# A change to a kernel

A Trainium2 kernel in Tile for eight cores. Each change is traced through the code before it is run; then its result is given, and at the end why.

## The inputs

From the reference program:

~~~python
D_MODEL = 2048
BATCH = 1
SEQ = 512
DEPTH = 1
HEAD_DIM = 64
ATTN_HEADS = 16
ATTN_KV_HEADS = 4
ATTN_GROUP = ATTN_HEADS // ATTN_KV_HEADS
ATTN_WIDTH = ATTN_HEADS * HEAD_DIM
KV_WIDTH = ATTN_KV_HEADS * HEAD_DIM
WINDOW = 128
BLOCK = 128
RWKV_HEADS = 16
RWKV_HEAD_SIZE = 64
RWKV_WIDTH = RWKV_HEADS * RWKV_HEAD_SIZE
DECAY_RANK = 64
ICLR_RANK = 64
VRES_RANK = 32
GATE_RANK = 160
SHIFT_WIDTH = 3 * RWKV_WIDTH + DECAY_RANK + ICLR_RANK + GATE_RANK
FFN_HIDDEN = -(-8 * D_MODEL // (3 * 256)) * 256
IN_SPLITS = (ATTN_WIDTH, KV_WIDTH, KV_WIDTH, SHIFT_WIDTH, D_MODEL, D_MODEL)
N_IN = sum(IN_SPLITS)
NORM_EPS = 1e-5
LNX_EPS = 64e-5
kernel_name = 'hybrid_swa_sink_alibi_rwkv7_gated_swiglu'
_drawn_inputs = setup_float32
def setup_float32(seed: int = 0) -> dict:
    key = jax.random.key(0)
    ks = jax.random.split(key, 32)
    L, D, C = DEPTH, D_MODEL, RWKV_WIDTH
    def nrm(k, shape, scale):
        return jax.random.normal(k, shape, jnp.float32) * scale
    def uni(k, shape, lo, hi):
        return jax.random.uniform(k, shape, jnp.float32, lo, hi)
    return {
        'x': nrm(ks[0], (BATCH, SEQ, D), 1.0),
        'norm_mix': 1.0 + nrm(ks[1], (L, D), 0.02),
        'norm_ffn': 1.0 + nrm(ks[2], (L, D), 0.02),
        'norm_final': 1.0 + nrm(ks[3], (D,), 0.02),
        'w_in': nrm(ks[4], (L, D, N_IN), D ** -0.5),
        'attn_sinks': nrm(ks[5], (L, ATTN_HEADS), 0.5),
        'tshift_mix': uni(ks[6], (L, SHIFT_WIDTH), 0.0, 1.0),
        'decay_up': nrm(ks[7], (L, DECAY_RANK, C), 0.1 * DECAY_RANK ** -0.5),
        'decay_bias': uni(ks[8], (L, C), -5.0, 1.0),
        'iclr_up': nrm(ks[9], (L, ICLR_RANK, C), 0.1 * ICLR_RANK ** -0.5),
        'iclr_bias': nrm(ks[10], (L, C), 0.1),
        'gate_up': nrm(ks[11], (L, GATE_RANK, C), GATE_RANK ** -0.5),
        'k_k': 0.85 + nrm(ks[12], (L, C), 0.05),
        'k_a': 1.0 + nrm(ks[13], (L, C), 0.05),
        'r_k': nrm(ks[14], (L, RWKV_HEADS, RWKV_HEAD_SIZE), 0.1),
        'lnx_w': 1.0 + nrm(ks[15], (L, C), 0.02),
        'lnx_b': nrm(ks[16], (L, C), 0.02),
        'vres_down': nrm(ks[17], (L - 1, D, VRES_RANK), D ** -0.5),
        'vres_mix': uni(ks[18], (L - 1, VRES_RANK), 0.0, 1.0),
        'vres_up': nrm(ks[19], (L - 1, VRES_RANK, C), VRES_RANK ** -0.5),
        'vres_bias': 1.0 + nrm(ks[20], (L - 1, C), 0.1),
        'w_branch_attn': nrm(ks[21], (L, ATTN_WIDTH, D), ATTN_WIDTH ** -0.5),
        'w_branch_rwkv': nrm(ks[22], (L, C, D), C ** -0.5),
        'w_out': nrm(ks[23], (L, D, D), D ** -0.5),
        'ffn_gate': nrm(ks[24], (L, D, FFN_HIDDEN), D ** -0.5),
        'ffn_up': nrm(ks[25], (L, D, FFN_HIDDEN), D ** -0.5),
        'ffn_down': nrm(ks[26], (L, FFN_HIDDEN, D), FFN_HIDDEN ** -0.5),
    }
def setup_float32(seed=0):
    import zlib
    import numpy as np
    out = dict(_drawn_inputs(seed))
    spreads = {}
    factors = {'norm_mix': 4.288,
     'norm_ffn': 13.488,
     'norm_final': 25.405,
     'attn_sinks': 154.244,
     'decay_up': 22.786,
     'iclr_up': 4.41,
     'iclr_bias': 4.307,
     'k_k': 45.403,
     'k_a': 3.442,
     'lnx_w': 64.0,
     'lnx_b': 64.0}
    for name, (base, spread) in spreads.items():
        noise = np.random.default_rng([zlib.crc32(name.encode()), seed]).standard_normal(out[name].shape)
        drawn = base * np.exp(spread * noise) if base else spread * noise
        out[name] = __import__('jax').numpy.asarray(drawn.astype(out[name].dtype))
    for name, factor in factors.items():
        out[name] = (out[name] * factor).astype(out[name].dtype)
    return out
def setup_inputs():
    return {k: jnp.asarray(v).astype(jnp.bfloat16) for k, v in setup_float32(0).items()}
~~~

## The kernel

This version passes the check below. Parts that the changes do not touch are left out, as marked.

~~~python
from collections import deque
from contextlib import ExitStack
import numpy as np
import concourse.bass as bass
import concourse.tile as tile
from concourse import mybir
AF = mybir.ActivationFunctionType
OP = mybir.AluOpType
AX = mybir.AxisListType
BF = mybir.dt.bfloat16
F32 = mybir.dt.float32
I16 = mybir.dt.int16
I32T = mybir.dt.int32
ALL = ("core_a", "core_b", "hbm")
T = 512
D = 2048
RG = [list(range(8))]
CDEC = float(np.exp(-0.5))
SQD = float(np.sqrt(2048.0))
def input_shard_spec():
    col = (None, None, ALL)
    vec = (None, ALL)
    return {
        "decay_up": col, "iclr_up": col, "gate_up": col,
        "decay_bias": vec, "iclr_bias": vec, "k_k": vec, "k_a": vec,
        "lnx_w": vec, "lnx_b": vec, "r_k": (None, ALL, None),
        "attn_sinks": vec,
        "w_branch_attn": col, "w_branch_rwkv": col, "w_out": col,
        "ffn_gate": col, "ffn_up": col, "ffn_down": (None, ALL, None),
    }
# ... lines 31 to 57 left out
def kernel(tc, ins, outs):
    nc = tc.nc
    V, S, G, PE = nc.vector, nc.scalar, nc.gpsimd, nc.tensor
# ... lines 61 to 66 left out
    fl_d = nc.inline_tensor((np.arange(8) > 0).astype(np.float32)[None, :], name="fld")
    pid = nc.sync.partition_id()
    pidv = nc.vector.partition_id()
    es = ExitStack()
    with es:
        cst = es.enter_context(tc.sbuf_pool(name="cst", bufs=1))
# ... lines 73 to 75 left out
        sbe = e1.enter_context(tc.sbuf_pool(name="sbe", bufs=1))
        sb = e1.enter_context(tc.sbuf_pool(name="sb", bufs=1))
# ... lines 78 to 82 left out
        ET = mybir.EngineType
# ... lines 84 to 86 left out
        def mmps(shape=(128, 512), dt=F32):
            return psm.tile(list(shape), dt, name="mm", tag="mm")
        def rwps(shape=(128, 512), dt=F32):
            return psr.tile(list(shape), dt, name="rw", tag="rw")
        def rsqrt(x, n, iters=2):
            y = tny.tile([128, n], F32, name="rq_y%d" % n)
            t_ = tny.tile([128, n], F32, name="rq_t%d" % n)
            V.tensor_scalar(y[:].bitcast(I32T), x[:].bitcast(I32T), -0.5, 1597463007.0, OP.mult, OP.add)
            for _ in range(iters):
                V.scalar_tensor_tensor(t_[:], y[:], -0.5, y[:], OP.mult, OP.mult)
                V.tensor_tensor(t_[:], t_[:], x[:], OP.mult)
                V.scalar_tensor_tensor(y[:], t_[:], 1.5, y[:], OP.add, OP.mult)
            return y
        def rsqrt1(x):
            y = tny.tile([128, 1], F32, name="rq_y1")
            t_ = tny.tile([128, 1], F32, name="rq_t1")
            xh = tny.tile([128, 1], F32, name="rq_h1")
            V.tensor_scalar(y[:].bitcast(I32T), x[:].bitcast(I32T), -0.5, 1597463007.0, OP.mult, OP.add)
            V.tensor_scalar(xh[:], x[:], -0.5, None, OP.mult)
            for _ in range(2):
                V.scalar_tensor_tensor(t_[:], y[:], xh[:], y[:], OP.mult, OP.mult)
                V.scalar_tensor_tensor(y[:], t_[:], 1.5, y[:], OP.add, OP.mult)
            return y
        win = ins["w_in"][0, :, :].rearrange("(k p) n -> p k n", p=128)
        cb = cst.tile([128, cb_np.shape[1]], BF, name="cb")
        hTq = [pj.tile([128, 8, 8, 66], BF, name="hT%d" % i) for i in range(2)]
        w_gb = pj.tile([128, 16, 256], BF, name="w_gb")
        w_ga = pj.tile([128, 16, 256], BF, name="w_ga")
        w_rkv = pj.tile([128, 3, 16, 128], BF, name="w_rkv")
        w_r, w_k, w_v = (w_rkv[:, j, :, :] for j in range(3))
        w_lr = pj.tile([128, 16, 288], BF, name="w_lr", tag="w_lr")
        nc.scalar.dma_start(out=cb[:, 0:128], in_=cb_d[:, 0:128])
        ngx = sb.tile([32, 128], BF, name="ngx")
        nc.scalar.dma_start(out=ngx[0:16, :], in_=ins["norm_mix"][0, :].rearrange("(k p) -> k p", p=128))
        x64 = sb.tile([128, 1024], BF, name="x64", tag="ya4")
        for h in range(2):
            nc.sync.dma_start(out=x64[64 * h:64 * h + 64, :], in_=ins["x"][0, bass.ds(pid * 64, 64), h * 1024:(h + 1) * 1024])
        prev = nc.sync.snap(((pid + 7) % 8) * 64 + 63)
        nc.sync.dma_start(out=ngx[16:32, :], in_=ins["x"][0, bass.ds(prev, 1), :].rearrange("a (k p) -> (a k) p", p=128))
        flag = sb.tile([128, 1], F32, name="flag")
        nc.sync.dma_start(out=flag[:], in_=fl_d[0, bass.ds(pid, 1)].partition_broadcast(128))
        f32c = cst.tile([128, f32_np.shape[1]], F32, name="f32c")
        nc.sync.dma_start(out=f32c[:, 514:578], in_=f32_d[:, 514:578])
        nc.sync.dma_start(out=w_lr[:], in_=win[:, :, 4608:4896])
        prw = sb.tile([16, 128], BF, name="prw")
        G.memset(prw[:], 0.0)
        ts_ = ins["tshift_mix"]
        nc.sync.dma_start(out=prw[3:5, :], in_=ts_[0, 3072:3328].rearrange("(a b) -> a b", a=2))
        nc.sync.dma_start(out=prw[5:6, 0:32], in_=ts_[0:1, 3328:3360])
        for j in range(3):
            nc.sync.dma_start(out=prw[j:j + 1, :], in_=ts_[0:1, bass.ds(pid * 128 + j * 1024, 128)])
        for j, n in ((6, "decay_bias"), (7, "iclr_bias"), (8, "k_k"), (9, "k_a"), (11, "lnx_w"), (12, "lnx_b")):
            nc.sync.dma_start(out=prw[j:j + 1, :], in_=ins[n][0:1, :])
        nc.sync.dma_start(out=prw[10:11, :], in_=ins["r_k"][0:1, :, :].rearrange("a h n -> a (h n)"))
        nc.sync.dma_start(out=prw[13:15, :], in_=ins["norm_ffn"][0, bass.ds(pid * 256, 256)].rearrange("(m p) -> m p", p=128))
        nc.sync.dma_start(out=w_k, in_=win[:, :, bass.ds(pid * 128 + 2560, 128)])
        dup_up = cst.tile([128, 128], BF, name="dup_up")
        nc.sync.dma_start(out=dup_up[0:64, :], in_=ins["decay_up"][0, :, :])
        nc.sync.dma_start(out=dup_up[64:128, :], in_=ins["iclr_up"][0, :, :])
        gup = cst.tile([128, 2, 128], BF, name="gup")
        nc.sync.dma_start(out=gup[:, 0, :], in_=ins["gate_up"][0, 0:128, :])
        nc.sync.dma_start(out=gup[0:32, 1, :], in_=ins["gate_up"][0, 128:160, :])
        warm = sb.tile([128, T], BF, name="warm")
        V.memset(warm[:], 0.0)
        RS = sb.tile([128, T], F32, name="RS")
        onef = sb.tile([128, 128], F32, name="onef")
        V.memset(onef[:], 1.0)
        hsq = [sbe.tile([128, 8, 66], BF, name="hs%d" % i) for i in range(2)]
        for i in range(2):
            G.memset(hsq[i][:, :, 65:66], 0.0)
        lrs = sb.tile([128, 3, 65], F32, name="lrs")
        G.memset(lrs[:], 0.0)
        mk = cst.tile([128, 6, 128], I16, name="mk")
        slope = cst.tile([128, 2], F32, name="slope")
        sinkb = cst.tile([128, 2], BF, name="sinkb")
        gf = cst.tile([128, 256], BF, name="gf")
        I = cb[:, 0:128]
        BO = cb[:, 128:256]
        CEN = cb[:, 256:384]
        ONES = cb[:, 384:512]
        DUP = cb[:, 512:640]
        LOW0 = cb[:, 640:768]
        LV = [cb[:, 768 + 128 * l:896 + 128 * l] for l in range(7)]
        ALI = f32c[:, 0:256]
        B8 = f32c[:, 256:384]
        I32 = f32c[:, 384:512]
        IND32 = f32c[:, 512:514]
        I64x2 = f32c[:, 514:578]
        wps = mmps()
        for i in range(16):
            PE.matmul(wps[:], lhsT=warm[:, 0:128], rhs=warm[:], start=True, stop=True)
        kact = [(k % 2) * 8 + k // 2 for k in range(16)]
        byk = lambda t_: t_.rearrange("p (h k) -> p k h", h=2)
        gmix = cst.tile([128, 8, 2], F32, name="gmix")
        gflat = gmix[:].rearrange("p k h -> p (k h)")
        ngp = mmps((128, 32), BF)
        PE.transpose(ngp[:], ngx[:], I[0:32, 0:32])
        V.tensor_scalar(gmix[:], byk(ngp[:, 0:16]), SQD, None, OP.mult)
        pf = cst.tile([128, 16], F32, name="pf")
        omm = cst.tile([128, 8], F32, name="omm")
        ss2 = cst.tile([128, 2], F32, name="ss2")
        junk = sb.tile([128, 1024], BF, name="junk", tag="ya_all")
        xpv = sb.tile([128, 8, 2], F32, name="xpv")
        S.activation(xpv[:], byk(ngp[:, 16:32]), AF.Copy, scale=flag[:])
        S.activation(junk[:], x64[:], AF.Square, accum_out=ss2[:, 0:1])
        S.activation(junk[:, 0:16], xpv[:].rearrange("p k h -> p (k h)"), AF.Square, accum_out=ss2[:, 1:2])
        for i in range(2):
            tps = rwps((128, 4, 128), BF)
            for k in range(4):
                PE.transpose(tps[:, k, :], x64[:, (4 * i + k) * 128:(4 * i + k + 1) * 128], I)
            V.tensor_tensor(hsq[i][:, :, 1:65], tps[:].rearrange("p k (h t) -> p (k h) t", h=2),
                            gflat[:, 8 * i:8 * i + 8].unsqueeze(2).broadcast_to([128, 8, 64]), OP.mult)
            V.tensor_tensor(hsq[i][:, :, 0], xpv[:, 4 * i:4 * i + 4, :].rearrange("p k h -> p (k h)"), gflat[:, 8 * i:8 * i + 8], OP.mult)
        def allgather(dst, src, pat="R p f -> S p R f", stream=None):
            with tc.collective(replica_groups=RG, shared_outs=[dst], sems=1, stream=stream) as cc:
                (r,) = cc.sems
                inc = cc.remote_dma_broadcast_einops(dst, src, remote_sem=r, repeat=pat)
                cc.wait_inc(r, inc, acquire=[dst])
        for i in range(2):
            allgather(hTq[i][:].rearrange("p r k t -> p r (k t)"), hsq[i][:].rearrange("p k t -> p (k t)"), stream="s%d" % i)
        ssb = sbe.tile([128, 2, 128], F32, name="ssb")
        V.tensor_copy(ssb[:], ss2[:].unsqueeze(2).broadcast_to([128, 2, 128]))
        ssp = mmps((128, 65))
        PE.matmul(ssp[:, 0:1], lhsT=ssb[:, 1, :], rhs=onef[:, 0:1], start=True, stop=True)
        PE.matmul(ssp[:, 1:65], lhsT=ssb[:, 0, :], rhs=I64x2, start=True, stop=True)
        ssi = tny.tile([128, 65], F32, name="ssi")
        V.tensor_scalar(ssi[:], ssp[:], 2048e-5, None, OP.add)
        rsl = rsqrt(ssi, 65)
        RSr = sbe.tile([1, 8, 64], F32, name="RSr")
        allgather(RSr[:], rsl[0:1, 1:65], stream="f0")
        lrp = mmps((128, 3, 65))
        for m, (c0, n) in enumerate(((0, 128), (128, 128), (256, 32))):
            for k in range(16):
# ... lines 220 to 228 left out
        lrd = sbe.tile([128, 3, 64], F32, name="lrd")
# ... lines 230 to 232 left out
        lra = sbe.tile([128, 3, 64], BF, name="lra")
        S.activation(lra[0:64, 0, :], lrd[0:64, 0, :], AF.Tanh)
        V.tensor_copy(lra[64:128, 0, :], lrd[64:128, 0, :])
        lrt = sbe.tile([128, 2, 64], F32, name="lrt")
        S.activation(lrt[:], lrd[:, 1:3, :], AF.Tanh, scale=0.5)
        V.tensor_scalar(lra[:, 1:3, :], lrt[:], 0.5, 0.5, OP.mult, OP.add)
        lrall = sbe.tile([128, 8, 192], BF, name="lrall")
        allgather(lrall[:], lra[:].rearrange("p a b -> p (a b)"), stream="f1")
        lrv = lrall[:].rearrange("p r (a b) -> p r a b", a=3)
        def hold(t_, *src):
            G.tensor_copy(t_, src[0])
        w_qkv = pj.tile([128, 2, 16, 128], BF, name="w_qkv", tag="w_lr")
        w_q = w_qkv[:, 0, :, :]
        w_kv = w_qkv[:, 1, :, :]
        w_b = sp_.tile([128, 2, 8, 256], BF, name="w_b", tag="w_b")
        w_ba, w_br = w_b[:, 0], w_b[:, 1]
        w_o = sp_.tile([128, 16, 256], BF, name="w_o", tag="w_o")
        xmy = sp_.tile([128, 4, 256], BF, name="xmy")
# ... lines 251 to 267 left out
        nc.sync.dma_start(out=w_br, in_=ins["w_branch_rwkv"][0, :, :].rearrange("(k p) n -> p k n", p=128))
        nc.sync.dma_start(out=xmy[:], in_=ins["x"][0, :, bass.ds(pid * 256, 256)].rearrange("(i p) n -> p i n", p=128))
        nc.sync.dma_start(out=w_o[:], in_=ins["w_out"][0, :, :].rearrange("(k p) n -> p k n", p=128))
        SC = []
        for c in range(4):
            t_ = sb.tile([128, 2, 4, 128], BF, name="SC%d" % c)
            G.memset(t_[:, 0, :, :], 0.0)
            SC.append(t_)
        Lp = sb.tile([128, 4, 130], F32, name="Lp", tag="Lp")
        G.memset(Lp[:, :, 0:1], 0.0)
        G.memset(Lp[:, :, 129:130], 0.0)
        MT = [None]
        St = [None]
        for i in range(2):
            t_ = sb.tile([128, 128], BF, name="MT%d" % i)
            G.memset(t_[:], 0.0)
            MT.append(t_)
        for i in range(3):
            t_ = sb.tile([128, 128], BF, name="St%d" % i)
            G.memset(t_[:], 0.0)
            St.append(t_)
        bias = sb.tile([128, 2, 256], F32, name="bias")
        for h in range(2):
            G.tensor_scalar(bias[:, h, :], ALI, slope[:, h:h + 1], None, OP.mult)
        X, XT = [], []
        for g in range(2):
            X.append(wk.tile([128, 4, 128], BF, name="X%d" % g))
            XT.append(wk.tile([128, 4, 128], BF, name="XT%d" % g))
            for t_ in (X[g], XT[g]):
                G.tensor_copy(t_[:], I.unsqueeze(1).broadcast_to([128, 4, 128]))
        rsps = mmps()
        PE.matmul(rsps[:], lhsT=onef[0:1, :], rhs=RSr[:].rearrange("p r t -> p (r t)"), start=True, stop=True)
        S.copy(RS[:], rsps[:])
        RSt = RS[:]
        def hrhs(k):
            return hTq[k // 8][:, :, k % 8, 1:65]
        def proj(w, c0, n=128):
            ps = mmps()
            for k in range(16):
                PE.matmul(ps[0:n, :], lhsT=w[:, kact[k], c0:c0 + n], rhs=hrhs(k), start=(k == 0), stop=(k == 15))
            return ps
        pend = deque()
        def later(n, lhs, rhs, post):
            hold_ = {}
            def one(k):
                if k == 0:
                    hold_["ps"] = mmps()
                PE.matmul(hold_["ps"][:], lhsT=lhs(k), rhs=rhs(k), start=(k == 0), stop=(k == n - 1))
                if k == n - 1:
                    post(hold_["ps"])
            for k in range(n):
                pend.append(lambda k=k: one(k))
        def fill(n):
            for _ in range(n):
                if pend:
                    pend.popleft()()
        def later_proj(w, c0, post):
            later(16, lambda k: w[:, kact[k], c0:c0 + 128], hrhs, post)
        q_sb = sb.tile([128, T], BF, name="q_sb")
        kv_sb = sb.tile([128, T], BF, name="kv_sb")
        k2 = sb.tile([128, T], BF, name="k2")
        vat = sb.tile([128, 4, 64], BF, name="vat")
        ta = sb.tile([128, 2, T], BF, name="ta")
        tb = sb.tile([128, 2, T], BF, name="tb")
        later_proj(w_q, 0, lambda ps: V.scalar_tensor_tensor(q_sb[:], ps[:], 0.125, RSt, OP.mult, OP.mult))
        def kv_post(ps):
            V.tensor_tensor(kv_sb[:], ps[:], RSt, OP.mult)
        later_proj(w_kv, 0, kv_post)
        def gate_post(t_, m):
            def post(ps):
                pr = wk.tile([128, T + 2], F32, name="pr", tag="pr")
                V.tensor_tensor(pr[:, 0:T], ps[:], RSt, OP.mult)
                S.activation(t_[:, m, :], pr[:, 0:T], AF.Tanh, scale=0.5)
            return post
        for t_, w in ((ta, w_ga), (tb, w_gb)):
            for m in range(2):
                later_proj(w, m * 128, gate_post(t_, m))
        f0 = sb.tile([128, 4], F32, name="f0")
        def shift(ps, j, name):
            o = (sb if name == "v_s" else sbe).tile([128, T], BF, name=name)
            pr = wk.tile([128, T + 2], F32, name="pr", tag="pr")
            V.memset(pr[:, 0:2], 0.0)
            V.tensor_tensor(pr[:, 2:514], ps[:], RSt, OP.mult)
            t_ = wk.tile([128, T], F32, name="sht", tag="sht")
            S.activation(t_[:], pr[:, 2:514], AF.Copy, scale=omm[:, j:j + 1])
            V.scalar_tensor_tensor(o[:], pr[:, 1:513], pf[:, j:j + 1], t_[:], OP.mult, OP.add)
            G.tensor_copy(f0[:, j:j + 1], t_[:, 0:1])
            return o
        k_s = shift(proj(w_k, 0), 1, "k_s")
        sq = sbe.tile([128, T], BF, name="sq")
        S.activation(sq[:], k_s[:], AF.Square, scale=pf[:, 8:9])
        r_s = shift(proj(w_r, 0), 0, "r_s")
        n8 = rwps((128, 8))
        for c in range(4):
            PE.matmul(n8[:, 2 * c:2 * c + 2], lhsT=sq[:, c * 128:(c + 1) * 128], rhs=BO[:, 0:128:64], start=True, stop=True)
        nx = tny.tile([128, 8], F32, name="nx")
        V.tensor_scalar(nx[:], n8[:], 1e-24, None, OP.max)
        rn8 = rsqrt(nx, 8)
        rnb = sbe.tile([128, 4, 128], BF, name="rnb")
        V.tensor_copy(rnb[:].rearrange("p c (h d) -> p (c h) d", h=2), rn8[:].unsqueeze(2).broadcast_to([128, 8, 64]))
        zp = rwps()
        PE.matmul(zp[:], lhsT=dup_up[0:64, :], rhs=lrv[0:64, :, 0, :], start=True, stop=True)
        sig = sb.tile([128, T], F32, name="sig", tag="sig")
        S.activation(sig[:], zp[:], AF.Tanh, bias=omm[:, 4:5], scale=0.5)
        V.tensor_scalar(sig[:], sig[:], 0.5, 0.5, OP.mult, OP.add)
        ap_ = rwps()
        PE.matmul(ap_[:], lhsT=dup_up[64:128, :], rhs=lrv[64:128, :, 0, :], start=True, stop=True)
        a_s = sbe.tile([128, T], BF, name="a_s")
        S.activation(a_s[:], ap_[:], AF.Tanh, bias=omm[:, 5:6], scale=0.5)
        S.activation(f0[:, 3:4], ap_[:, 0:1], AF.Tanh, bias=omm[:, 5:6], scale=0.5)
        for c in range(4):
            V.tensor_tensor_scan(Lp[:, c, 1:129], ONES, sig[:, c * 128:(c + 1) * 128], 0.0, OP.mult, OP.add)
        Lc = sbe.tile([128, 4, 130], F32, name="Lc", tag="Lc")
        V.tensor_tensor(Lc[:], Lp[:], Lp[:, :, 64:65].broadcast_to([128, 4, 130]), OP.subtract)
        Ep = sbe.tile([128, 4, 130], BF, name="Ep")
        En = sbe.tile([128, 4, 130], BF, name="En")
        S.activation(Ep[:], Lc[:], AF.Exp, scale=-CDEC)
        S.activation(En[:], Lc[:], AF.Exp, scale=CDEC)
        V.tensor_scalar(a_s[:], a_s[:], 0.5, 0.5, OP.mult, OP.add)
        km = sbe.tile([128, T], BF, name="km")
        V.tensor_scalar(km[:], a_s[:], pf[:, 9:10], omm[:, 3:4], OP.mult, OP.add)
        V.tensor_tensor(km[:], km[:], k_s[:], OP.mult)
        G.tensor_scalar(f0[:, 3:4], f0[:, 3:4], 0.5, 0.5, OP.mult, OP.add)
        G.tensor_scalar(f0[:, 3:4], f0[:, 3:4], pf[:, 9:10], omm[:, 3:4], OP.mult, OP.add)
        G.tensor_tensor(f0[:, 3:4], f0[:, 3:4], f0[:, 1:2], OP.mult)
        G.tensor_tensor(f0[:, 3:4], f0[:, 3:4], f0[:, 0:1], OP.mult)
        v4 = lambda t_: t_[:].rearrange("p (c t) -> p c t", c=4)
        AR = sbe.tile([128, 4, 2, 128], BF, name="AR")
        V.tensor_tensor(AR[:, :, 1, :], v4(r_s), Ep[:, :, 1:129], OP.mult)
        kt = sbe.tile([128, 4, 128], BF, name="kt")
        V.tensor_tensor(kt[:], v4(km), En[:, :, 1:129], OP.mult)
        vps = proj(w_v, 0)
        nn = rwps()
        for c in range(4):
            PE.matmul(nn[:, c * 128:(c + 1) * 128], lhsT=rnb[:, c, :], rhs=I, start=True, stop=True)
        kkn = sbe.tile([128, T], BF, name="kkn")
        V.scalar_tensor_tensor(kkn[:], k_s[:], pf[:, 8:9], nn[:], OP.mult, OP.mult)
        V.scalar_tensor_tensor(AR[:, :, 0, :], v4(kkn), -1.0, Ep[:, :, 0:128], OP.mult, OP.mult)
        be = sbe.tile([128, T], BF, name="be")
        V.tensor_tensor(be[:], kkn[:], a_s[:], OP.mult)
        bt = sbe.tile([128, 4, 128], BF, name="bt")
        V.tensor_tensor(bt[:], v4(be), En[:, :, 1:129], OP.mult)
        gam = sb.tile([128, 4], F32, name="gam")
        V.tensor_tensor(gam[:, 0:3], Lc[:, 0:3, 128], Lp[:, 1:4, 64], OP.add)
        S.activation(gam[:, 0:3], gam[:, 0:3], AF.Exp, scale=-CDEC)
        gp = rwps()
        PE.matmul(gp[:], lhsT=gup[:, 0, :], rhs=lrv[:, :, 1, :], start=True, stop=False)
        PE.matmul(gp[:], lhsT=gup[0:32, 1, :], rhs=lrv[0:32, :, 2, :], start=False, stop=True)
        g_s = sb.tile([128, T], BF, name="g_s")
        S.copy(g_s[:], gp[:])
        fill(24)
        v_s = shift(vps, 2, "v_s")
        rk = sb.tile([128, T], BF, name="rk")
        def tokmaj(src3, name, eng):
            tp = rwps((128, 4, 128), BF)
            for c in range(4):
                PE.transpose(tp[:, c, :], src3[:, c, :], I)
            o = sb.tile([128, 4, 128], BF, name=name)
            eng(o[:], tp[:])
            return o
        sinkf = sb.tile([128, 2], F32, name="sinkf")
        V.tensor_copy(sinkf[:], sinkb[:])
        ya = sb.tile([128, T], BF, name="ya")
        ya_all = sb.tile([128, 8, T], BF, name="ya_all", tag="ya_all")
        Pms = {}
        def attn_kv():
            kd = mmps()
            PE.matmul(kd[:], lhsT=DUP[0:64, :], rhs=kv_sb[0:64, :], start=True, stop=True)
            S.copy(k2[:], kd[:])
            vtp = mmps((128, 4, 64), BF)
            for b in range(4):
                PE.transpose(vtp[:, b, :], kv_sb[64:128, b * 128:(b + 1) * 128], I[64:128, 64:128])
            S.copy(vat[:], vtp[:])
        def attn_scores(b):
            lo = 0 if b else 128
            sc = wk.tile([128, 2, 256], F32, name="sc")
            for h in range(2):
                hp = slice(64 * h, 64 * h + 64)
                ps = mmps((128, 256))
                PE.matmul(ps[:, lo:256], lhsT=q_sb[hp, b * 128:(b + 1) * 128],
                          rhs=k2[hp, (b - 1) * 128 + lo:(b + 1) * 128], start=True, stop=True)
                V.tensor_tensor(sc[:, h, lo:256], ps[:, lo:256], bias[:, h, lo:256], OP.add)
            mx = tny.tile([128, 2], F32, name="mx")
            V.tensor_reduce(mx[:], sc[:, :, lo:256], AX.X, OP.max)
            V.tensor_tensor(mx[:], mx[:], sinkf[:], OP.max)
            nmx = tny.tile([128, 2], F32, name="nmx")
            V.tensor_scalar(nmx[:], mx[:], -1.0, None, OP.mult)
            den = tny.tile([128, 2], F32, name="den")
            Pm = wk.tile([128, 2, 256], BF, name="Pm")
            for h in range(2):
                S.activation(Pm[:, h, lo:256], sc[:, h, lo:256], AF.Exp, bias=nmx[:, h:h + 1], accum_out=den[:, h:h + 1])
            es_ = tny.tile([128, 2], F32, name="es_")
# ... lines 460 to 466 left out
        def attn_pv(b):
# ... lines 468 to 473 left out
            PT = wk.tile([128, 2, 2, 128], BF, name="PT")
# ... lines 475 to 477 left out
            for h in range(2):
# ... lines 479 to 481 left out
                PE.matmul(op_[hp, :], lhsT=vat[:, b, :], rhs=PT[:, h, 1, :], start=(b == 0), stop=True)
            S.copy(ya[:, b * 128:(b + 1) * 128], op_[:])
        ms.close()
        for c in range(4):
            for h in range(2):
                hp = slice(64 * h, 64 * h + 64)
                ps = rwps((128, 4, 128))
                PE.matmul(ps[:, 0:2, :], lhsT=bt[hp, c, :], rhs=AR[hp, c, :, :], start=True, stop=True)
                PE.matmul(ps[:, 2:4, :], lhsT=kt[hp, c, :], rhs=AR[hp, c, :, :], start=True, stop=True)
                if h == 0:
                    V.copy_predicated(SC[c][:, h, :, :], mk[:, 0:4, :], ps[:])
                else:
                    o = SC[c][:, h, :, :]
                    S.copy(o, ps[:])
                    G.affine_select(o[:, 0:3:2, :], o[:, 0:3:2, :], pattern=[[0, 2], [1, 128]], base=0,
                                    channel_multiplier=-1, compare_op=OP.is_gt, fill=0.0)
                    G.affine_select(o[:, 1:4:2, :], o[:, 1:4:2, :], pattern=[[0, 2], [1, 128]], base=0,
                                    channel_multiplier=-1, compare_op=OP.is_ge, fill=0.0)
                fill(1)
        s0 = rwps((1, 2))
        PE.matmul(s0[:], lhsT=f0[:, 3:4], rhs=IND32, start=True, stop=True)
        V.tensor_copy(SC[0][0:1, :, 3, 0], s0[:])
        b4_ = lambda m: m.unsqueeze(1).broadcast_to([128, 4, 128])
        for g in range(2):
            ps = [rwps((128, 2, 128)) for _ in range(2)]
            for h in range(2):
                hp = slice(64 * h, 64 * h + 64)
                for j in range(2):
                    PE.matmul(ps[h][:, j, :], lhsT=AR[hp, 2 * g + j, 0, :], rhs=bt[hp, 2 * g + j, :], start=True, stop=True)
                V.copy_predicated(X[g][:, h:4:2, :], mk[:, 4:5, :].broadcast_to([128, 2, 128]), ps[h][:])
            for j in range(2):
                V.copy_predicated(XT[g][:, 2 * j:2 * j + 2, :], mk[:, 5:6, :].broadcast_to([128, 2, 128]), SC[2 * g + j][:, :, 0, :])
            fill(2)
        NO = {}
        for l in range(1, 7):
            for g in range(2):
                t_ = wk.tile([128, 4, 128], BF, name="NO%d" % g, bufs=3)
                for j in range(2):
                    G.tensor_tensor(t_[:, 2 * j:2 * j + 2, :], SC[2 * g + j][:, :, 0, :], LV[l].unsqueeze(1).broadcast_to([128, 2, 128]), OP.mult)
                NO[l, g] = t_
        btok = tokmaj(bt[:], "btok", S.copy)
        ktok = tokmaj(kt[:], "ktok", S.copy)
        vtok = tokmaj(v4(v_s), "vtok", S.copy)
        AQ = [sb.tile([128, 4, 128], BF, name="AQ%d" % g) for g in range(2)]
        tp = rwps((128, 4, 128), BF)
        for c in range(4):
            PE.transpose(tp[:, c, :], AR[:, c, 0, :], I)
        for g in range(2):
            S.copy(AQ[g][:, :, 0:64], tp[:, 2 * g:2 * g + 2, :].rearrange("p c (h d) -> p (c h) d", h=2))
        for g in range(2):
            ps = rwps((128, 4, 64))
            for j in range(4):
                c, h = 2 * g + j // 2, j % 2
                PE.matmul(ps[:, j, :], lhsT=SC[c][:, h, 2, :], rhs=vtok[:, c, 64 * h:64 * h + 64], start=True, stop=True)
            S.copy(AQ[g][:, :, 64:128], ps[:])
        fill(2)
        attn_kv()
        for l in range(1, 7):
            T1 = []
            for g in range(2):
                ps = rwps((128, 4, 128))
                for j in range(4):
                    PE.matmul(ps[:, j, :], lhsT=NO[l, g][:, j, :], rhs=X[g][:, j, :], start=True, stop=True)
                t_ = wk.tile([128, 4, 128], BF, name="T1%d" % g)
                V.tensor_tensor(t_[:], ps[:], b4_(I), OP.add)
                T1.append(t_)
            fill(3)
            if l == 1:
                V.scalar_tensor_tensor(rk[:], r_s[:], pf[:, 10:11], km[:], OP.mult, OP.mult)
                bps = rwps()
                PE.matmul(bps[:], lhsT=BO, rhs=rk[:], start=True, stop=True)
                bv = sb.tile([128, T], F32, name="bv", tag="sig")
                V.tensor_tensor(bv[:], bps[:], v_s[:], OP.mult)
                V.tensor_scalar(bv[:], bv[:], pf[:, 12:13], None, OP.add)
            if l >= 2 and l < 6:
                attn_scores(l - 2)
            for g in range(2):
                XTn = wk.tile([128, 4, 128], BF, name="XT%d" % g)
                Xn = wk.tile([128, 4, 128], BF, name="X%d" % g)
# ... lines 561 to 574 left out
        PQ = []
        for g in range(2):
# ... lines 577 to 579 left out
            t_ = sb.tile([128, 4, 128], BF, name="PQ%d" % g)
# ... lines 581 to 584 left out
        Gs = sb.tile([128, 3, 64], F32, name="Gs")
# ... lines 586 to 609 left out
        Wt = sb.tile([128, 3, 128], BF, name="Wt")
# ... lines 611 to 619 left out
        yr = sb.tile([128, T], BF, name="yr")
        st = tny.tile([128, 8, 6], F32, name="gn_st")
        mv = tny.tile([128, 8, 2], F32, name="gn_mv")
# ... lines 623 to 636 left out
        ve = tny.tile([128, 8], F32, name="gn_v")
        V.tensor_scalar(ve[:], mv[:, :, 1], 64e-5, None, OP.add)
        yrs = rsqrt(ve, 8)
        nmr = tny.tile([128, 8], F32, name="gn_n")
        V.scalar_tensor_tensor(nmr[:], mv[:, :, 0], -1.0, yrs[:], OP.mult, OP.mult)
        fill(1000)
        xT = sp_.tile([128, 2, T], F32, name="xT")
# ... lines 644 to 648 left out
        ma = sb.tile([128, 2, T], F32, name="ma", tag="ya4")
# ... lines 650 to 654 left out
        for g in range(2):
            yn = wk.tile([128, 4, 64], BF, name="yn")
# ... lines 657 to 666 left out
        for g in range(2):
            cs = slice(g * 256, (g + 1) * 256)
            yb = wk.tile([128, 256], F32, name="yb")
# ... lines 670 to 676 left out
        w_u345 = fw.tile([128, 16, 640], BF, name="w_u345")
        yr_all = [fw.tile([128, 8, 256], BF, name="yr_all%d" % g) for g in range(2)]
        w_u01 = fw.tile([128, 16, 512], BF, name="w_u01")
        w_u2 = fw.tile([128, 16, 256], BF, name="w_u2")
# ... lines 681 to 691 left out
        for g in range(2):
            t_ = sp_.tile([128, 2, 256], BF, name="mg%d" % g)
            gs = slice(g * 256, (g + 1) * 256)
            for m in range(2):
# ... lines 696 to 698 left out
                mb = wk.tile([128, 256], F32, name="mb", tag="sht")
# ... lines 700 to 703 left out
        sb = es.enter_context(tc.sbuf_pool(name="sb2", bufs=1, reuse_waits="tile"))
        wk = es.enter_context(tc.sbuf_pool(name="wk2", bufs=2, reuse_waits="tile"))
        mg_all = []
        for g in range(2):
            t_ = sb.tile([128, 8, 512], BF, name="mg_all%d" % g)
# ... lines 709 to 714 left out
        def wout_mm(g, m, ps, k0, k1):
            for k in range(k0, k1):
                PE.matmul(ps[:], lhsT=w_o[:, k, m * 128:(m + 1) * 128], rhs=mg_all[g][:, k, :], start=(k == 0), stop=(k == 15))
        def wout_post(g, m, ps):
            V.scalar_tensor_tensor(x2s[g][:, m, :], ps[:], 0.5, xT[:, m, g * 256:(g + 1) * 256], OP.mult, OP.add)
            V.tensor_scalar(xgs[g][:, m, :], x2s[g][:, m, :], pf[:, 13 + m:14 + m], None, OP.mult)
            S.activation(x2sq[g][:, m, :], x2s[g][:, m, :], AF.Square)
        def xg_gather(g):
# ... lines 723 to 725 left out
            ssr = sb.tile([1, 256], F32, name="ssr%d" % g)
            S.copy(ssr[:], sp[:])
            xga = sb.tile([128, 8, 512], BF, name="xg_all%d" % g)
            ss_all = sb.tile([8, 256], F32, name="ss_all%d" % g)
# ... lines 730 to 736 left out
        def residual(i):
            tp = rwps((128, 256))
            for m in range(2):
                PE.transpose(tp[:, m * 128:(m + 1) * 128], x2s[i // 2][:, m, (i % 2) * 128:(i % 2 + 1) * 128], I32)
            x2tok = sb.tile([128, 256], F32, name="x2tok%d" % i)
            S.copy(x2tok[:], tp[:])
            x2toks.append(x2tok)
        xgs, x2sq = [], []
        for g in range(2):
            x2s.append(sb.tile([128, 2, 256], F32, name="x2_%d" % g))
            xgs.append(sb.tile([128, 2, 256], BF, name="xg_%d" % g))
            x2sq.append(sb.tile([128, 2, 256], BF, name="x2sq%d" % g))
# ... lines 749 to 765 left out
        def ffn_scales(g):
            s4 = rwps((128, 2))
            for i in range(2):
                PE.matmul(s4[:, i:i + 1], lhsT=s4sb[g][:, i * 128:(i + 1) * 128], rhs=IND32[0:8, 0:1], start=True, stop=True)
            s4s = tny.tile([128, 2], F32, name="s4s")
            V.tensor_scalar(s4s[:], s4[:], 2048e-5, None, OP.add)
            rs4 = rsqrt(s4s, 2)
            rs4b = sb.tile([128, 2, 128], F32, name="rs4b%d" % g)
            V.tensor_copy(rs4b[:], rs4[:].unsqueeze(2).broadcast_to([128, 2, 128]))
            return rs4b
        def ffn_scales2(g, rs4b):
            sp = rwps((128, 256))
            for i in range(2):
                PE.matmul(sp[:, i * 128:(i + 1) * 128], lhsT=rs4b[:, i, :], rhs=I32, start=True, stop=True)
            rsu = sb.tile([128, 256], F32, name="rsu%d" % g)
            rsg = sb.tile([128, 256], F32, name="rsg%d" % g)
            V.tensor_scalar(rsg[:], sp[:], SQD * 0.5, None, OP.mult)
            V.tensor_scalar(rsu[:], sp[:], SQD, None, OP.mult)
            return rsg, rsu
        G.tensor_copy(w_u345[0:1, 0, 0:640:320], xg_all[0][0:1, 0, 0:2])
# ... lines 786 to 789 left out
        wd = sb.tile([128, 6, D], BF, name="wd")
        G.memset(wd[64:128, 5, :], 0.0)
        G.tensor_copy(wd[0:1, :, 0:1], xg_all[1][0:1, 0:6, 0:1])
        for j in range(5):
            nc.sync.dma_start(out=wd[:, j, :], in_=ins["ffn_down"][0, j * 128:(j + 1) * 128, :])
        nc.sync.dma_start(out=wd[0:64, 5, :], in_=ins["ffn_down"][0, 640:704, :])
        for t_i in range(16):
            nc.sync.dma_start(out=gf[t_i * 8:(t_i + 1) * 8, :], in_=ins["norm_final"][:].rearrange("(c f) -> c f", c=8))
        def glu(hid, sc_, pg, pu, gp_, up_, n, j):
            rsg, rsu = sc_
            g2 = wk.tile([128, 256], F32, name="g2", tag="g2")
            th = wk.tile([128, 256], F32, name="th", tag="th")
            u2 = wk.tile([128, 256], F32, name="u2", tag="u2")
            V.tensor_tensor(g2[0:n, :], pg[gp_, :], rsg[gp_, :], OP.mult)
            S.activation(th[0:n, :], g2[0:n, :], AF.Tanh)
            V.tensor_tensor(u2[0:n, :], pu[up_, :], rsu[up_, :], OP.mult)
            V.scalar_tensor_tensor(g2[0:n, :], th[0:n, :], 1.0, g2[0:n, :], OP.add, OP.mult)
            V.tensor_tensor(hid[0:n, j, :], g2[0:n, :], u2[0:n, :], OP.mult)
        fos = {}
        def down(hid, i, mid=None):
            snd = wk.tile([128, D], BF, name="snd", tag="snd")
            il = i % 2
            for n in range(4):
                if n == 3 and mid:
                    mid()
                ps = mmps()
                for j in range(6):
                    PE.matmul(ps[:], lhsT=hid[:, j, il * 128:(il + 1) * 128], rhs=wd[:, j, n * 512:(n + 1) * 512],
# ... lines 818 to 824 left out
            rcv = wk.tile([128, 8, 256], BF, name="rcv", tag="rcv")
# ... lines 826 to 829 left out
        def final_a(i, rcv):
            ps = rwps((128, 256))
            for r in range(8):
                PE.matmul(ps[:], lhsT=I, rhs=rcv[:, r, :], start=(r == 0), stop=(r == 7))
            fj = wk.tile([128, 256], F32, name="fj", tag="u2")
            fs = wk.tile([128, 1], F32, name="fs", tag="fs")
            S.activation(fj[:], ps[:], AF.Square, accum_out=fs[:])
            fos[i] = (ps, fs)
        def final_b(i):
            ps, fs = fos.pop(i)
            ps2 = rwps((128, 1))
            PE.matmul(ps2[:], lhsT=B8, rhs=fs[:], start=True, stop=True)
            fr = wk.tile([128, 1], F32, name="fr", tag="fr")
            V.tensor_scalar(fr[:], ps2[:], 1.0 / 2048, 1e-5, OP.mult, OP.add)
            fr = rsqrt1(fr)
            fo = wk.tile([128, 256], BF, name="fo", tag="fo")
            V.scalar_tensor_tensor(fo[:], ps[:], fr[:], gf[:], OP.mult, OP.mult)
            fa = wk.tile([128, 8, 256], BF, name="fa", tag="fa")
            allgather(fa[:], fo[:], stream="f%d" % (i % 2))
            nc.sync.dma_start(out=outs[0][0, i * 128:(i + 1) * 128, :].rearrange("(r t) (c f) -> (t c) r f", r=8, c=8), in_=fa[:])
        rcvs = []
        for g in range(2):
            xgv = xg_all[g][:].rearrange("p r (m t) -> p (r m) t", m=2)
            hid = sb.tile([128, 6, 256], BF, name="hid%d" % g)
            G.memset(hid[64:128, 5, :], 0.0)
            def gumm(wc):
                ps = mmps((128, 256))
                for k in range(16):
                    PE.matmul(ps[:], lhsT=wc[0][:, k, wc[1]:wc[1] + 128], rhs=xgv[:, k, :], start=(k == 0), stop=(k == 15))
                return ps
# ... lines 860 to 879 left out
~~~

## The check

Each version is built for the chip and then run in the instruction-level simulator with its race detector on. The run must end, and the outputs must be finite and agree with the reference within bounds. A version can fail by a data race, a semaphore race, a deadlock, NaN or inf, wrong values, a read of memory that it has not written, or a refusal by the build. The simulator fills memory that was never written with NaN and refuses most reads of bytes that still belong to an earlier tile. Tile gives a tile its slot at its first write; tiles of one tag take their slots in the order in which the code first writes them, while other ready work may be reordered; a deadlock over slots is found when the kernel is built.

## Change 1, to the kernel above

~~~diff
--- before.py
+++ after.py
@@ -116,36 +116,37 @@
         w_r, w_k, w_v = (w_rkv[:, j, :, :] for j in range(3))
         w_lr = pj.tile([128, 16, 288], BF, name="w_lr", tag="w_lr")
         nc.scalar.dma_start(out=cb[:, 0:128], in_=cb_d[:, 0:128])
-        ngx = sb.tile([32, 128], BF, name="ngx")
-        nc.scalar.dma_start(out=ngx[0:16, :], in_=ins["norm_mix"][0, :].rearrange("(k p) -> k p", p=128))
+        ngr = sb.tile([16, 128], BF, name="ngr")
+        nc.scalar.dma_start(out=ngr[:], in_=ins["norm_mix"][0, :].rearrange("(k p) -> k p", p=128))
         x64 = sb.tile([128, 1024], BF, name="x64", tag="ya4")
         for h in range(2):
             nc.sync.dma_start(out=x64[64 * h:64 * h + 64, :], in_=ins["x"][0, bass.ds(pid * 64, 64), h * 1024:(h + 1) * 1024])
+        nc.sync.dma_start(out=w_lr[:], in_=win[:, :, 4608:4896])
+        nc.sync.dma_start(out=w_k, in_=win[:, :, bass.ds(pid * 128 + 2560, 128)])
         prev = nc.sync.snap(((pid + 7) % 8) * 64 + 63)
-        nc.sync.dma_start(out=ngx[16:32, :], in_=ins["x"][0, bass.ds(prev, 1), :].rearrange("a (k p) -> (a k) p", p=128))
-        flag = sb.tile([128, 1], F32, name="flag")
-        nc.sync.dma_start(out=flag[:], in_=fl_d[0, bass.ds(pid, 1)].partition_broadcast(128))
-        f32c = cst.tile([128, f32_np.shape[1]], F32, name="f32c")
-        nc.sync.dma_start(out=f32c[:, 514:578], in_=f32_d[:, 514:578])
-        nc.sync.dma_start(out=w_lr[:], in_=win[:, :, 4608:4896])
+        xpr = sb.tile([16, 128], BF, name="xpr")
         prw = sb.tile([16, 128], BF, name="prw")
         G.memset(prw[:], 0.0)
         ts_ = ins["tshift_mix"]
-        nc.sync.dma_start(out=prw[3:5, :], in_=ts_[0, 3072:3328].rearrange("(a b) -> a b", a=2))
-        nc.sync.dma_start(out=prw[5:6, 0:32], in_=ts_[0:1, 3328:3360])
+        f32c = cst.tile([128, f32_np.shape[1]], F32, name="f32c")
+        nc.scalar.dma_start(out=f32c[:, 514:578], in_=f32_d[:, 514:578])
+        nc.scalar.dma_start(out=prw[3:5, :], in_=ts_[0, 3072:3328].rearrange("(a b) -> a b", a=2))
+        nc.scalar.dma_start(out=prw[5:6, 0:32], in_=ts_[0:1, 3328:3360])
+        for j, n in ((6, "decay_bias"), (7, "iclr_bias"), (8, "k_k"), (9, "k_a"), (11, "lnx_w"), (12, "lnx_b")):
+            nc.scalar.dma_start(out=prw[j:j + 1, :], in_=ins[n][0:1, :])
+        nc.scalar.dma_start(out=prw[10:11, :], in_=ins["r_k"][0:1, :, :].rearrange("a h n -> a (h n)"))
+        nc.sync.dma_start(out=xpr[:], in_=ins["x"][0, bass.ds(prev, 1), :].rearrange("a (k p) -> (a k) p", p=128))
+        flag = sb.tile([128, 1], F32, name="flag")
+        nc.sync.dma_start(out=flag[:], in_=fl_d[0, bass.ds(pid, 1)].partition_broadcast(128))
         for j in range(3):
             nc.sync.dma_start(out=prw[j:j + 1, :], in_=ts_[0:1, bass.ds(pid * 128 + j * 1024, 128)])
-        for j, n in ((6, "decay_bias"), (7, "iclr_bias"), (8, "k_k"), (9, "k_a"), (11, "lnx_w"), (12, "lnx_b")):
-            nc.sync.dma_start(out=prw[j:j + 1, :], in_=ins[n][0:1, :])
-        nc.sync.dma_start(out=prw[10:11, :], in_=ins["r_k"][0:1, :, :].rearrange("a h n -> a (h n)"))
         nc.sync.dma_start(out=prw[13:15, :], in_=ins["norm_ffn"][0, bass.ds(pid * 256, 256)].rearrange("(m p) -> m p", p=128))
-        nc.sync.dma_start(out=w_k, in_=win[:, :, bass.ds(pid * 128 + 2560, 128)])
         dup_up = cst.tile([128, 128], BF, name="dup_up")
-        nc.sync.dma_start(out=dup_up[0:64, :], in_=ins["decay_up"][0, :, :])
-        nc.sync.dma_start(out=dup_up[64:128, :], in_=ins["iclr_up"][0, :, :])
         gup = cst.tile([128, 2, 128], BF, name="gup")
-        nc.sync.dma_start(out=gup[:, 0, :], in_=ins["gate_up"][0, 0:128, :])
-        nc.sync.dma_start(out=gup[0:32, 1, :], in_=ins["gate_up"][0, 128:160, :])
+        G.dma_start(out=dup_up[0:64, :], in_=ins["decay_up"][0, :, :])
+        G.dma_start(out=dup_up[64:128, :], in_=ins["iclr_up"][0, :, :])
+        G.dma_start(out=gup[:, 0, :], in_=ins["gate_up"][0, 0:128, :])
+        G.dma_start(out=gup[0:32, 1, :], in_=ins["gate_up"][0, 128:160, :])
         warm = sb.tile([128, T], BF, name="warm")
         V.memset(warm[:], 0.0)
         RS = sb.tile([128, T], F32, name="RS")
@@ -172,28 +173,32 @@
         I32 = f32c[:, 384:512]
         IND32 = f32c[:, 512:514]
         I64x2 = f32c[:, 514:578]
+        S.activation(warm[0:1, 0:1], warm[0:1, 1:2], AF.Tanh)
         wps = mmps()
-        for i in range(16):
-            PE.matmul(wps[:], lhsT=warm[:, 0:128], rhs=warm[:], start=True, stop=True)
+        for i in range(9):
+            PE.matmul(wps[:, 0:384], lhsT=warm[:, 128:256], rhs=warm[:, 128:512], start=True, stop=True)
         kact = [(k % 2) * 8 + k // 2 for k in range(16)]
         byk = lambda t_: t_.rearrange("p (h k) -> p k h", h=2)
         gmix = cst.tile([128, 8, 2], F32, name="gmix")
         gflat = gmix[:].rearrange("p k h -> p (k h)")
-        ngp = mmps((128, 32), BF)
-        PE.transpose(ngp[:], ngx[:], I[0:32, 0:32])
-        V.tensor_scalar(gmix[:], byk(ngp[:, 0:16]), SQD, None, OP.mult)
+        ngp = mmps((128, 16), BF)
+        PE.transpose(ngp[:], ngr[:], I[0:16, 0:16])
+        V.tensor_scalar(gmix[:], byk(ngp[:]), SQD, None, OP.mult)
         pf = cst.tile([128, 16], F32, name="pf")
         omm = cst.tile([128, 8], F32, name="omm")
         ss2 = cst.tile([128, 2], F32, name="ss2")
         junk = sb.tile([128, 1024], BF, name="junk", tag="ya_all")
         xpv = sb.tile([128, 8, 2], F32, name="xpv")
-        S.activation(xpv[:], byk(ngp[:, 16:32]), AF.Copy, scale=flag[:])
         S.activation(junk[:], x64[:], AF.Square, accum_out=ss2[:, 0:1])
-        S.activation(junk[:, 0:16], xpv[:].rearrange("p k h -> p (k h)"), AF.Square, accum_out=ss2[:, 1:2])
         for i in range(2):
             tps = rwps((128, 4, 128), BF)
             for k in range(4):
                 PE.transpose(tps[:, k, :], x64[:, (4 * i + k) * 128:(4 * i + k + 1) * 128], I)
+            if i == 0:
+                xpp = mmps((128, 16), BF)
+                PE.transpose(xpp[:], xpr[:], I[0:16, 0:16])
+                S.activation(xpv[:], byk(xpp[:]), AF.Copy, scale=flag[:])
+                S.activation(junk[:, 0:16], xpv[:].rearrange("p k h -> p (k h)"), AF.Square, accum_out=ss2[:, 1:2])
             V.tensor_tensor(hsq[i][:, :, 1:65], tps[:].rearrange("p k (h t) -> p (k h) t", h=2),
                             gflat[:, 8 * i:8 * i + 8].unsqueeze(2).broadcast_to([128, 8, 64]), OP.mult)
             V.tensor_tensor(hsq[i][:, :, 0], xpv[:, 4 * i:4 * i + 4, :].rearrange("p k h -> p (k h)"), gflat[:, 8 * i:8 * i + 8], OP.mult)
@@ -286,18 +291,12 @@
             t_ = sb.tile([128, 128], BF, name="St%d" % i)
             G.memset(t_[:], 0.0)
             St.append(t_)
-        bias = sb.tile([128, 2, 256], F32, name="bias")
-        for h in range(2):
-            G.tensor_scalar(bias[:, h, :], ALI, slope[:, h:h + 1], None, OP.mult)
         X, XT = [], []
         for g in range(2):
             X.append(wk.tile([128, 4, 128], BF, name="X%d" % g))
             XT.append(wk.tile([128, 4, 128], BF, name="XT%d" % g))
             for t_ in (X[g], XT[g]):
                 G.tensor_copy(t_[:], I.unsqueeze(1).broadcast_to([128, 4, 128]))
-        rsps = mmps()
-        PE.matmul(rsps[:], lhsT=onef[0:1, :], rhs=RSr[:].rearrange("p r t -> p (r t)"), start=True, stop=True)
-        S.copy(RS[:], rsps[:])
         RSt = RS[:]
         def hrhs(k):
             return hTq[k // 8][:, :, k % 8, 1:65]
@@ -353,10 +352,13 @@
             V.scalar_tensor_tensor(o[:], pr[:, 1:513], pf[:, j:j + 1], t_[:], OP.mult, OP.add)
             G.tensor_copy(f0[:, j:j + 1], t_[:, 0:1])
             return o
-        k_s = shift(proj(w_k, 0), 1, "k_s")
+        kps = proj(w_k, 0)
+        rsps = mmps()
+        PE.matmul(rsps[:], lhsT=onef[0:1, :], rhs=RSr[:].rearrange("p r t -> p (r t)"), start=True, stop=True)
+        S.copy(RS[:], rsps[:])
+        k_s = shift(kps, 1, "k_s")
         sq = sbe.tile([128, T], BF, name="sq")
         S.activation(sq[:], k_s[:], AF.Square, scale=pf[:, 8:9])
-        r_s = shift(proj(w_r, 0), 0, "r_s")
         n8 = rwps((128, 8))
         for c in range(4):
             PE.matmul(n8[:, 2 * c:2 * c + 2], lhsT=sq[:, c * 128:(c + 1) * 128], rhs=BO[:, 0:128:64], start=True, stop=True)
@@ -377,6 +379,7 @@
         S.activation(f0[:, 3:4], ap_[:, 0:1], AF.Tanh, bias=omm[:, 5:6], scale=0.5)
         for c in range(4):
             V.tensor_tensor_scan(Lp[:, c, 1:129], ONES, sig[:, c * 128:(c + 1) * 128], 0.0, OP.mult, OP.add)
+        rps = proj(w_r, 0)
         Lc = sbe.tile([128, 4, 130], F32, name="Lc", tag="Lc")
         V.tensor_tensor(Lc[:], Lp[:], Lp[:, :, 64:65].broadcast_to([128, 4, 130]), OP.subtract)
         Ep = sbe.tile([128, 4, 130], BF, name="Ep")
@@ -387,6 +390,12 @@
         km = sbe.tile([128, T], BF, name="km")
         V.tensor_scalar(km[:], a_s[:], pf[:, 9:10], omm[:, 3:4], OP.mult, OP.add)
         V.tensor_tensor(km[:], km[:], k_s[:], OP.mult)
+        nn = rwps()
+        for c in range(4):
+            PE.matmul(nn[:, c * 128:(c + 1) * 128], lhsT=rnb[:, c, :], rhs=I, start=True, stop=True)
+        kkn = sbe.tile([128, T], BF, name="kkn")
+        V.scalar_tensor_tensor(kkn[:], k_s[:], pf[:, 8:9], nn[:], OP.mult, OP.mult)
+        r_s = shift(rps, 0, "r_s")
         G.tensor_scalar(f0[:, 3:4], f0[:, 3:4], 0.5, 0.5, OP.mult, OP.add)
         G.tensor_scalar(f0[:, 3:4], f0[:, 3:4], pf[:, 9:10], omm[:, 3:4], OP.mult, OP.add)
         G.tensor_tensor(f0[:, 3:4], f0[:, 3:4], f0[:, 1:2], OP.mult)
@@ -397,11 +406,6 @@
         kt = sbe.tile([128, 4, 128], BF, name="kt")
         V.tensor_tensor(kt[:], v4(km), En[:, :, 1:129], OP.mult)
         vps = proj(w_v, 0)
-        nn = rwps()
-        for c in range(4):
-            PE.matmul(nn[:, c * 128:(c + 1) * 128], lhsT=rnb[:, c, :], rhs=I, start=True, stop=True)
-        kkn = sbe.tile([128, T], BF, name="kkn")
-        V.scalar_tensor_tensor(kkn[:], k_s[:], pf[:, 8:9], nn[:], OP.mult, OP.mult)
         V.scalar_tensor_tensor(AR[:, :, 0, :], v4(kkn), -1.0, Ep[:, :, 0:128], OP.mult, OP.mult)
         be = sbe.tile([128, T], BF, name="be")
         V.tensor_tensor(be[:], kkn[:], a_s[:], OP.mult)
@@ -415,7 +419,7 @@
         PE.matmul(gp[:], lhsT=gup[0:32, 1, :], rhs=lrv[0:32, :, 2, :], start=False, stop=True)
         g_s = sb.tile([128, T], BF, name="g_s")
         S.copy(g_s[:], gp[:])
-        fill(24)
+        fill(12)
         v_s = shift(vps, 2, "v_s")
         rk = sb.tile([128, T], BF, name="rk")
         def tokmaj(src3, name, eng):
@@ -425,6 +429,9 @@
             o = sb.tile([128, 4, 128], BF, name=name)
             eng(o[:], tp[:])
             return o
+        bias = sb.tile([128, 2, 256], F32, name="bias")
+        for h in range(2):
+            G.tensor_scalar(bias[:, h, :], ALI, slope[:, h:h + 1], None, OP.mult)
         sinkf = sb.tile([128, 2], F32, name="sinkf")
         V.tensor_copy(sinkf[:], sinkb[:])
         ya = sb.tile([128, T], BF, name="ya")
@@ -497,7 +504,7 @@
                                     channel_multiplier=-1, compare_op=OP.is_gt, fill=0.0)
                     G.affine_select(o[:, 1:4:2, :], o[:, 1:4:2, :], pattern=[[0, 2], [1, 128]], base=0,
                                     channel_multiplier=-1, compare_op=OP.is_ge, fill=0.0)
-                fill(1)
+                    fill(2)
         s0 = rwps((1, 2))
         PE.matmul(s0[:], lhsT=f0[:, 3:4], rhs=IND32, start=True, stop=True)
         V.tensor_copy(SC[0][0:1, :, 3, 0], s0[:])
@@ -535,6 +542,7 @@
                 PE.matmul(ps[:, j, :], lhsT=SC[c][:, h, 2, :], rhs=vtok[:, c, 64 * h:64 * h + 64], start=True, stop=True)
             S.copy(AQ[g][:, :, 64:128], ps[:])
         fill(2)
+        fill(len(pend) - 64)
         attn_kv()
         for l in range(1, 7):
             T1 = []
@@ -793,8 +801,7 @@
         for j in range(5):
             nc.sync.dma_start(out=wd[:, j, :], in_=ins["ffn_down"][0, j * 128:(j + 1) * 128, :])
         nc.sync.dma_start(out=wd[0:64, 5, :], in_=ins["ffn_down"][0, 640:704, :])
-        for t_i in range(16):
-            nc.sync.dma_start(out=gf[t_i * 8:(t_i + 1) * 8, :], in_=ins["norm_final"][:].rearrange("(c f) -> c f", c=8))
+        nc.sync.dma_start(out=gf[:], in_=ins["norm_final"][:].rearrange("(c f) -> c f", c=8).unsqueeze(0).broadcast_to([16, 8, 256]))
         def glu(hid, sc_, pg, pu, gp_, up_, n, j):
             rsg, rsu = sc_
             g2 = wk.tile([128, 256], F32, name="g2", tag="g2")
~~~

### Trace

1. The diff, hunk by hunk.
 - Loads: `ngx` [32,128] becomes `ngr` [16,128] and `xpr` [16,128] in `sb`. `w_lr` and `w_k` load earlier on SP. Nine `prw`/`f32c` loads move to the ACT queue, and the `dup_up`/`gup` loads to the GpSimd queue.
 - Warm-up: one Tanh on `warm[0:1,...]`; nine matmuls into `wps[:, 0:384]`, down from sixteen.
 - `ngp` shrinks to [128,16]; a new `xpp` in tag "mm" is made at `i == 0`, with the two `xpv` activations after it.
 - `bias` and the `RS` computation move later. `kps` and `rps` are named, and `r_s`, `nn`, `kkn` are re-placed.
 - `fill(24)` becomes 12, `fill(1)` becomes `fill(2)` inside the else, and `fill(len(pend) - 64)` is new.
 - `gf` loads by one broadcast DMA in place of 16.
 Deciding or partly relevant lines left out: the pool `bufs` counts, lines 220-232 and 251-267, and most of attn_scores and attn_pv.

2. `prw` writes. `G.memset(prw[:], 0.0)` is written before any DMA into `prw`. Scalar loads give rows 3,4, row 5 (0:32), 6,7,8,9,11,12 and 10; sync loads give 0..2 and 13,14. Row 15 stays zero from the memset. The set equals the old one and the rows are disjoint. Do the loads on two queues need ordering with one another? They touch different rows, and the memset-to-DMA order is a write-after-write that Tile's tracking turns into a wait. The consumer follows in the code and waits for each DMA's semaphore.

3. GpSimd loads. `G.dma_start(out=dup_up[0:64, :], in_=ins["decay_up"][0, :, :])` moves bf16 to bf16, without transpose. The Trainium skill's DMA page limits only the plain transpose to HWDGE; a plain copy from GpSimd is legal. `dup_up` rows 0:64 and 64:128, and `gup[:, 0, :]` and `gup[0:32, 1, :]`, are all still written. The only visible reads of `gup` plane 1 are `gup[0:32, 1, :]` with `lrv[0:32, :, 2, :]`, so the unwritten rows 32:128 are not touched.

4. Warm. `V.memset(warm[:], 0.0)` precedes the new `S.activation(warm[0:1, 0:1], warm[0:1, 1:2], AF.Tanh)`. It reads column 1 and writes column 0. The matmuls read columns 128:256 and 128:512, hence 384 output columns, which is 1536 bytes and one bank. There is no overlap with column 0, and `wps` has no reader in view.

5. The split of `ngx`. `ngr` is written by `nc.scalar.dma_start(out=ngr[:]...)`, [16,128] against `(k p) -> k p` with k=16. `PE.transpose(ngp[:], ngr[:], I[0:16, 0:16])` gives [128,16] bf16; 16 elements is an even contiguous run, so the paired 2-byte writes that the Trainium skill's PSUM page describes land in place. `byk(ngp[:])` takes (h=2, k=8) to [128,8,2], matching `gmix`.
 `xpr` is DMA-written [16,128], transposed to `xpp`, then `S.activation(xpv[:], byk(xpp[:]), AF.Copy, scale=flag[:])`. Both `flag` and `xpr` are loaded in earlier lines.

6. First reads of `xpv`. At i=0 the V lines come after the `if` block, so `hsq[0][:, :, 0]` reads a written `xpv`; at i=1 the same tile is read, columns 4..7. `ss2[:, 1:2]` is written by the second Square, ahead of `V.tensor_copy(ssb[:], ss2[:]...)`. `junk[:, 0:16]` is overwritten after the 1024-column Square, both on ACT, and a tracked write-after-write.
 The "mm" order is now wps, ngp, xpp, ssp. `xpp` is released by one activation. No tile here holds a slot pending a later "mm" tile.

7. `RS`. `RSt = RS[:]` is only a view; its readers are `shift`, `kv_post`, `gate_post` and the q lambda. The first `shift` is `shift(kps, 1, "k_s")`, after `S.copy(RS[:], rsps[:])`. The first `fill` is later still. Lines up to the old position never had a written `RS`, so nothing earlier can be a reader that used to be satisfied.
 Does `kps` held while `rsps` is needed lock the slots? `kps` is released by shift, which needs `RS`, which needs `rsps`: two "mm" slots at once. The old code needs two as well: `vps` is open at `fill(24)`, where q opens a second tile and must finish and kv must open before `shift(vps)`. So at least two exist, which suffices here: `rsps` is freed by `S.copy`, and with just two `rps` then takes its slot.

8. `rps` and `nn`. PE order: kps, rsps, n8, zp, ap_, rps, nn, vps. `rps` is read by `shift(rps, 0, "r_s")`, which precedes `vps = proj(w_v, 0)` in the code. With two slots, `rps` needs one while kps is already read by `k_s`; `vps` takes another. "rw" order stays n8, zp, ap_, nn, gp. `nn` needs `rnb`, written before `zp`. `kkn` needs `k_s`, `pf` and `nn`, all earlier.
 Tag "pr"/"sht" order remains k, r, v.

9. `f0`. Column 0 is written by the `G.tensor_copy` inside `shift(rps, 0, ...)`; the reader `G.tensor_tensor(f0[:, 3:4], f0[:, 3:4], f0[:, 0:1], OP.mult)` follows it. Column 1 comes from `k_s`, column 3 from the ACT Tanh. `AR[:, :, 1, :]` reads `r_s` after it. The order is kept throughout.

10. The queue `pend`. Pushed: q 16, kv 16, four gates of 16 = 96. `fill(12)` leaves 84. The chunk loop calls `fill(2)` only for h=1: c=0 leaves 82, c=2 leaves 78, c=3 leaves 76. The two-trip X loop leaves 72, `fill(2)` leaves 70, and `fill(70 - 64)` pops 6, leaving 64.
 Popped: 32, so the last one is kv's k=15 and `kv_post` has been issued just before `attn_kv()` reads `kv_sb`. q's post ran at pop 16. Then the later fills, `fill(3)` and `fill(1000)` among them, drain the gates.
 During `shift(vps)` q is open at 12 with `vps`: two "mm" tiles. The chunk loop and X loop use only "rw". At `attn_kv` no tile is left open.

11. `bias`. It is now written after `v_s`; its reader is `attn_scores`, first called at l=2. `ALI` and `slope` are loaded in left-out lines before the old position, so they are also before the new one. `sb` is still open. Its own name gives its own slot, and the space growth is 256 bytes per partition for the split of `ngx`, before padding.

12. `gf`. `norm_final` as [8,256], `unsqueeze(0)` and `broadcast_to([16, 8, 256])`, against `gf[:]` of [128,256]. Values: partition t*8+c receives chunk c, the same map as the 16 old DMAs. Elements: 16·8·256 = 32768 = 128·256. The source repeats by a zero step, which the DMA page allows; the destination names each byte once and steps partitions in dim 0 only. Slowest dims are 16 and 128.
 Does the builder accept differing ranks, 3-D against 2-D? Every other `dma_start` in view has equal shapes, and the Trainium skill does not say whether ranks must agree. The counts match and the outer 128 splits as 16×8, so the pair can be described, but no line settles the build check.

13. Weighing. The two places where order could break, `RS` and `kv_sb`, close on `S.copy(RS[:], rsps[:])` before `shift(kps, ...)` and on the count 96 - 32 = 64 before `attn_kv()`. The riskiest new access is the `gf` load, closed for values and bytes by its 16·8·256 count; its only open risk is a refusal over shape. No certain fault follows, so the forecast is a pass, with a build refusal as the main alternative.

Verdict before the run: it passes the check (chance of passing: 80 in 100).

### Result

The version passed the check.

## Why change 1 passed

A near version read memory that it had not written, or went out of bounds:

~~~text
concourse.bass_interp.WorkerFailure: Worker process crashed during simulation: 1 (exit code 1), 2 (exit code 1), 3 (exit code 1), 4 (exit code 1), 5 (exit code 1), 7 (exit code 1), 8 (exit code 1)
Worker 1 raised RuntimeError: Attempt to read data for sbuf tensor kv_sb_383 (id: 65) accessed memory that's uninitialized
(The other workers' errors are in this exception's `raised`, and on stderr.)
~~~

From that version to this one:

~~~diff
--- before.py
+++ after.py
@@ -543,4 +543,5 @@
             S.copy(AQ[g][:, :, 64:128], ps[:])
         fill(2)
+        fill(len(pend) - 64)
         attn_kv()
         for l in range(1, 7):
~~~

The risk lies in the reads of `kv_sb` in `attn_kv()`. Its only printed write is `kv_post`, which `later_proj(w_kv, 0, kv_post)` runs when kv's last closure, `k == 15`, is popped. The queue gets 96 closures: q 16, kv 16, four gates of 16. Kv is complete only after 32 pops, with 64 left.

Change 1 thins the fillers: `fill(12)` takes 12, the chunk loop's `fill(2)`, now in the `else`, takes 8, the X loop's two `fill(2)` take 4, and the last `fill(2)` takes 2. That is 26, so 70 remain and kv stands at 10 of 16. `fill(len(pend) - 64)` pops the missing 6 and issues `kv_post` before `attn_kv()`.

The near version lacks only that line. It issues the matmul on `kv_sb[0:64, :]` with no earlier write, and the message names `kv_sb_383` as uninitialized. The likely reader is that DUP matmul; the message names no instruction.

Before the change the fills gave 24 + 8 + 4 + 2 = 38 pops, which covered kv.

The rule, from the code and the message: dependencies follow issue order, so a read issued before its write cannot wait for it. The moved `RS` is safe likewise, since `S.copy(RS[:], rsps[:])` precedes `shift(kps, 1, "k_s")`.

On a chip. No chip run of this version is shown, and a pass in the simulator leaves that open.

The trace in hindsight. The forecast was right. Step 10 decided it: 32 closures popped, 64 left, kv's k=15 issued before `attn_kv()`; the recount agrees, and the near version shows what happens at 26.

Step 1 is false at "Nine `prw`/`f32c` loads": ten move to the ACT queue, nine of `prw` and one of `f32c`. Step 10 is false at "use only "rw"": the `fill(2)` at c=2 pops number 17 and opens kv's "mm" tile, which stays open through the X loop. Step 1 is also wrong that most of `attn_scores` is left out: at most the seven lines 460 to 466 are missing from it. Step 7's argument that the old code needs two "mm" slots does not hold for kv: `shift(vps)` does not wait for kv, so kv need not come before it. The slot count stands in left-out lines; the pass shows that `rsps` got a slot while `kps` was held. None of these alters the verdict.

The pass settles step 12's doubt: the build takes the [16, 8, 256] source against `gf[:]`. Step 11 rested on left-out lines for the loads of `ALI` and `slope`.

To carry over. When a change alters how many deferred closures are popped before a consumer is issued, recount the pops and check that the closure whose post step writes the consumer's operand is among them.
